# A change to a kernel

A Trainium2 kernel in Tile. Each change is traced through the code before it is run; then its result is given, and at the end why.

## The inputs

From the reference program:

~~~python
D_MODEL = 1024
BATCH = 1
SEQ = 2048
DEPTH = 1
N_MEM = 256
CONV_WIDTH = D_MODEL // 2
CONV_KERNEL = 31
RET_WIDTH = D_MODEL - CONV_WIDTH
RET_HEADS = 4
RET_HEAD_DIM = RET_WIDTH // RET_HEADS
RET_CHUNK = 128
ROPE_BASE = 10000.0
IN_COLS = 2 * CONV_WIDTH + 4 * RET_WIDTH
SPLITS = (CONV_WIDTH, 2 * CONV_WIDTH, 2 * CONV_WIDTH + RET_WIDTH,
          2 * CONV_WIDTH + 2 * RET_WIDTH, 2 * CONV_WIDTH + 3 * RET_WIDTH)
XATTN_HEADS = 4
XATTN_HEAD_DIM = D_MODEL // XATTN_HEADS
D_FF = 4 * D_MODEL
LN_EPS = 1e-5
DN_ALPHA = (2.0 * DEPTH) ** 0.25
DN_BETA = (8.0 * DEPTH) ** -0.25
kernel_name = "deepnorm_conformer_retention_hybrid"
_first_inputs = setup_inputs
_narrow_inputs = setup_inputs
~~~

The reference program's inputs, by name, type and shape:

~~~text
x: float32 [1, 2048, 1024]
mem: float32 [1, 256, 1024]
w_in: float32 [1, 1024, 3072]
conv_w: float32 [1, 31, 512]
conv_b: float32 [1, 512]
conv_ln_g: float32 [1, 512]
conv_ln_b: float32 [1, 512]
ret_gn_g: float32 [1, 512]
ret_gn_b: float32 [1, 512]
w_out: float32 [1, 1024, 1024]
ln1_g: float32 [1, 1024]
ln1_b: float32 [1, 1024]
w_xq: float32 [1, 1024, 1024]
w_xk: float32 [1, 1024, 1024]
w_xv: float32 [1, 1024, 1024]
w_xo: float32 [1, 1024, 1024]
ln2_g: float32 [1, 1024]
ln2_b: float32 [1, 1024]
w_up: float32 [1, 1024, 4096]
w_down: float32 [1, 4096, 1024]
ln3_g: float32 [1, 1024]
ln3_b: float32 [1, 1024]
~~~

## The kernel

This version passes the check below. Parts that the changes do not touch are left out, as marked.

~~~python
import math
from contextlib import ExitStack
import numpy as np
import concourse.bass as bass
import concourse.tile as tile
from concourse import mybir
from concourse.masks import make_identity
from concourse._compat import with_exitstack
F32 = mybir.dt.float32
F32R = mybir.dt.float32r
AF = mybir.ActivationFunctionType
ALU = mybir.AluOpType
PSUM = bass.MemoryType.PSUM
P = 128
D = 1024
S = 2048
KT = D // P
T = 1024
NH = S // T
# ... lines 20 to 23 left out
NMEM = 256
XH = 4
DFF = 4096
FT = DFF // P
NF = FT // 2
DEEP = 4
EPS = 1e-5
ALPHA = 2.0 ** 0.25
BUFS = {"V": 3, "W": 1, "X": 16, "Ya": 10, "Yb": 6, "Z": 8, "R": 4, "B": 2, "Ha": 2, "Hb": 3, "Hc": 3}
@with_exitstack
def hybrid_layer(ctx: ExitStack, tc: tile.TileContext, a: dict, out: bass.AP):
    nc = tc.nc
    sp = nc.sync
    ordered = {"pe": False, "rest": False}
    def follow(ins, other):
        tc.add_manual_dep(ins.ins, other.ins.name,
                          mybir.DependencyInfo(mybir.DependencyClass.NoSync, mybir.DependencyReason.DATA),
                          reason="order as written")
    class Engine:
        def __init__(self, eng, kind):
            self.eng, self.kind, self.last = eng, kind, None
        def __getattr__(self, name):
            fn = getattr(self.eng, name)
            def op(*args, **kw):
                ins = fn(*args, **kw)
                if ordered[self.kind]:
                    if self.last is not None:
                        follow(ins, self.last)
                    self.last = ins
                return ins
            return op
    pe = Engine(nc.tensor, "pe")
    dve, act, pool = (Engine(e, "rest") for e in (nc.vector, nc.scalar, nc.gpsimd))
    scratch = ctx.enter_context(tc.tile_pool(name="scratch", bufs=1, space=bass.MemoryType.DRAM))
    cu_d = scratch.tile([4, P, S], F32, name="cu_d")
# ... lines 59 to 64 stand in the diff
    const = ctx.enter_context(tc.tile_pool(name="const", bufs=1))
    small = ctx.enter_context(tc.tile_pool(name="small", bufs=4))
    slots = ctx.enter_context(tc.tile_pool(name="slots", bufs=1))
    psum = ctx.enter_context(tc.tile_pool(name="psum", bufs=1, space=PSUM))
    def sb(tag, shape, name, dtype=F32):
        return slots.tile(shape, dtype, name=name, tag=tag, bufs=BUFS[tag])
    def pp(name, cols=512):
        return psum.tile([P, cols], F32, name=name, tag="p", bufs=3)
    def pt_(name):
        return psum.tile([P, 512], F32, name=name, tag="t", bufs=1)
    def psm(name, cols=512):
        return psum.tile([P, cols], F32, name=name, tag="s", bufs=2)
    def pw(name):
        return psum.tile([P, 512], F32, name=name, tag="w", bufs=2)
    last_load = [None]
    def load(dst, src):
        i = sp.dma_start(dst, src)
        if last_load[0] is not None:
            follow(i, last_load[0])
        last_load[0] = i
        return i
# ... lines 86 to 92 left out
        pe.matmul(ps, lhsT=lhsT, rhs=rhs, start=start, stop=stop, **kw)
    def transpose(dst, src):
        pe.transpose(dst, src, ident)
    def passes(ps, lhi, llo, rhi, rlo, first, last, **kw):
        matmul(ps, lhi, rhi, first, False, **kw)
        matmul(ps, lhi, rlo, False, False, **kw)
        matmul(ps, llo, rhi, False, last, **kw)
    def run(units, hooks):
        hooks = sorted(hooks, key=lambda q: q[0])
        for i, unit in enumerate(units):
            while hooks and hooks[0][0] <= i:
                hooks.pop(0)[1]()
            unit()
        for _, fn in hooks:
            fn()
# ... lines 108 to 118 left out
    def lo_dve(lo, raw, hi):
        dve.tensor_tensor(lo, raw, hi.bitcast(F32), op=ALU.subtract)
# ... lines 121 to 125 left out
    def mean_rstd(src, width, st=None):
# ... lines 127 to 138 left out
    def norm_late(z, st=None):
        mv, rs = mean_rstd(z, D, st)
        nb = small.tile([P, 1], F32, name="nb", tag="nb")
        pool.tensor_scalar(nb, mv[:, 0:1], rs, -1.0, op0=ALU.mult, op1=ALU.mult)
        return lambda: act.activation(z, z, AF.Identity, scale=rs, bias=nb)
    def affine(z, g, b, dst, cut=512):
        for eng, sl in ((dve, slice(0, cut)), (pool, slice(cut, 1024)))[:1 if cut == D else 2]:
            eng.tensor_tensor(z[:, sl], z[:, sl], g[:, sl], op=ALU.mult)
            eng.tensor_tensor(z[:, sl], z[:, sl], b[:, sl], op=ALU.add)
        return sp.dma_start(dst, z)
    def layer_norm(z, g, b, dst):
        norm(z)
        return affine(z, g, b, dst)
    def layer_norm_last(z, g, b, dst, st):
# ... lines 153 to 155 left out
        sl = slice(704, 1024)
# ... lines 157 to 186 left out
        for _ in range(n):
# ... lines 188 to 196 left out
    def queue_conv(h, c, tb, u):
        state = {}
        o = tb * 512
        def first():
# ... lines 201 to 206 left out
        def last():
            tap(TAPS - 1)
            ev = sb("Z", [P, 512], "cev")
            act.copy(ev, state["acc"])
            t0 = h * T + o
# ... lines 212 to 219 left out
    def split_next():
        raw_ahead(fed[1] + 4)
        _, split, raw = feed[fed[1]]
        fed[1] += 1
        split(raw)
    def feed_x(h, tb, k):
        def go():
            raw = sb("R", [P, 2, 512], "xraw")
            t0 = h * T + tb * 512
# ... lines 229 to 231 left out
            hi = sb("X", [P, 2, 512], "xhi", F32R)
            lo = sb("X", [P, 2, 512], "xlo", F32R)
# ... lines 234 to 237 left out
    def feed_w(i, k):
        def go():
            raw = sb("R", [P, 2, 384], "wraw")
            _, c, part = groups[i]
# ... lines 242 to 244 left out
            hi = sb("Ya" if k < 6 else "Yb", [P, 2, 384], "whi", F32R)
            lo = sb("Ya" if k < 4 else "Yb", [P, 2, 384], "wlo", F32R)
# ... lines 247 to 252 left out
            raw = sb("R", [P, D], "worw")
# ... lines 254 to 256 left out
            hi = sb("X", [P, D], "wohi", F32R)
            lo = sb("X", [P, D], "wolo", F32R)
# ... lines 259 to 263 left out
    states = sb("Z", [P, 2, HEADS, P], "states")
# ... lines 265 to 269 left out
    def head_tile(h, hd, tt, wg, sg, gn, extra):
        xt = xall[h, tt // 4]
        tk = slice((tt % 4) * P, (tt % 4 + 1) * P)
        gi = h * (T // P) + tt
        aux = sb("Hc", [P, 4, P], "aux")
        act.dma_start(aux[:, 0:2, :], a["rope"][gi])
        ps = pp("pjh", 384)
        def unit(k):
            xh, xl = xt[k // 2]
            wh, wl = wg[k // 2]
            passes(ps, xh[:, k % 2, tk], xl[:, k % 2, tk], wh[:, k % 2, :], wl[:, k % 2, :], k == 0, k == KT - 1)
        run([lambda k=k: unit(k) for k in range(KT)], stages() + extra + taps(2 if (h, hd) == (NH - 1, 3) and tt > 3 else 4 if tt else 2, 8))
        qk4 = ps[:, 0:256].rearrange("p (g s d) -> p g s d", g=2, s=2)
        rab = sb("Ha", [P, 512], "rab")
# ... lines 284 to 289 left out
        vt = aux[:, 2, :]
        act.activation(vt, ps[:, 256:384], AF.Copy, scale=vsc[:, hd:hd + 1])
        qkb = sb("Hb", [P, 512], "qkb")
        qk, qkT = qkb[:, 0:256], qkb[:, 256:512]
        dve.tensor_tensor(qk, rab[:, 0:256], rab[:, 256:512], op=ALU.add)
        new, old = states[:, gi % 2, hd, :], states[:, (gi + 1) % 2, hd, :]
# ... lines 296 to 303 left out
        def s1():
            pt = pt_("pt")
# ... lines 306 to 314 left out
        def s2():
# ... lines 316 to 319 left out
        def s3():
# ... lines 321 to 340 left out
        def s5():
# ... lines 342 to 348 left out
            t0 = h * T + tb * 512
# ... lines 350 to 352 left out
    NT = S // P
# ... lines 354 to 363 left out
    def load_b(tt):
        if tt % 2 == 0:
            t0 = tt * P
            for nm, src in (("c", cu_d), ("r", rt_d)):
                blk[nm, tt] = blk[nm, tt + 1] = sb("Ya", [P, 4, 256], nm + "blk")
                load(blk[nm, tt], src[:, :, t0:t0 + 256].rearrange("c p t -> p c t"))
        xr = sb("Z", [P, D], "xr")
        load(xr, a["x"][tt * P:(tt + 1) * P, :])
        ready[tt] = [xr]
    def prep_b(tt, bank):
        cblk = blk.pop(("c", tt))
        tk = slice((tt % 2) * P, (tt % 2 + 1) * P)
        pt = bank("bt")
# ... lines 377 to 379 left out
    def prep_b1(tt):
        xr, pt, mv, rs = ready[tt]
# ... lines 382 to 384 left out
        hhi = sb("Yb", [P, KT, P], "hhi", F32R)
        hlo = sb("Yb", [P, KT, P], "hlo", F32R)
        z = sb("Ha", [P, CW], "z")
        dve.scalar_tensor_tensor(z, pt, mv[:, 0:1], clg, op0=ALU.subtract, op1=ALU.mult)
        dve.scalar_tensor_tensor(z, z, rs, clb, op0=ALU.mult, op1=ALU.add)
        th = sb("Hb", [P, CW], "thb")
        act.activation(th, z, AF.Tanh, scale=0.5)
# ... lines 392 to 396 left out
    def prep_b2(tt):
        xr, hhi, hlo, z, _ = ready[tt]
# ... lines 399 to 401 left out
        h2 = hhi[:, 0:4, :].rearrange("p c t -> p (c t)")
        l2 = hlo[:, 0:4, :].rearrange("p c t -> p (c t)")
        act.mul(h2, pb, 0.5)
        dve.scalar_tensor_tensor(l2, pb, 0.5, h2.bitcast(F32), op0=ALU.mult, op1=ALU.subtract)
    def out_b(tt, hooks):
        xr, hhi, hlo = ready.pop(tt)[:3]
        ps = [pp("po") for _ in range(2)]
        def unit(n, i):
            sl = slice(n * 512, (n + 1) * 512)
            k = order[i]
            whi, wlo = wout[k]
            passes(ps[n], hhi[:, k, :], hlo[:, k, :], whi[:, sl], wlo[:, sl], i == 0, i == KT - 1)
            if i == KT - 1:
                dve.scalar_tensor_tensor(xr[:, sl], xr[:, sl], ALPHA, ps[n], op0=ALU.mult, op1=ALU.add)
# ... lines 416 to 419 left out
        run([lambda q=q: unit(*q) for q in seq], hooks)
# ... lines 421 to 424 left out
    def tail_hooks(tt):
        hooks = {1: [(1, load_cln)], 5: [(1, lambda: prep_b(0, pp)), (7, lambda: prep_b1(0))],
# ... lines 427 to 431 left out
            raw = sb("R", [P, 4, NMEM], "mraw")
            load(raw, a["memT"][:, k:k + 4, :])
            hi = sb("Ya", [P, 4, NMEM], "mhi", F32R)
            lo = sb("Ya", [P, 4, NMEM], "mlo", F32R)
# ... lines 436 to 439 left out
        raw = sb("R", [P, D], "craw")
        load(raw, a[w][i])
        hi = sb(tag, [P, D], "chi", F32R)
        lo = sb(tag, [P, D], "clo", F32R)
# ... lines 444 to 460 left out
    for _ in range(2 * len(KP)):
# ... lines 462 to 464 left out
    for gi, (h, c, part) in enumerate(groups):
        wg = wq.pop(gi)
        if part == 0:
            u = sb("Z", [P, TAPS - 1 + T], "u")
# ... lines 469 to 472 left out
            sg = sb("Z", [P, T], "sg")
            for tb in range(2):
                ps = [pp("pj") for _ in range(3)]
                th = sb("Z", [P, 2, 512], "th")
# ... lines 477 to 490 left out
                at = 24 if gi == 0 and tb == 0 else 16
                hooks = stages() + taps(14 if tb == 0 else 15, 24) + [(at, gate_u)]
# ... lines 493 to 501 left out
        else:
            gn = {}
            for tt in range(T // P):
                last = h == NH - 1 and c == 3
                hooks = tail_hooks(tt) if last else []
# ... lines 507 to 511 left out
    for tt in range(NT):
        hooks = stages()
        if tt + 2 < NT:
            load_b(tt + 2)
        if tt == 0:
            for k in range(4):
                split_next()
            hooks = [(n - n // 3, fn) for n, fn in hooks]
            hooks += [(n, lambda: [fn() for _, fn in stages()]) for n in (9, 12, 15)]
            l1g, l1b = [bcast("B", [n], D)[0] for n in ("ln1_g", "ln1_b")]
            hooks += [(1, lambda: prep_b(1, pp)), (4, lambda: prep_b1(1)), (5, lambda: ready[1][4]())]
        if tt + 2 < NT:
            at = 2 if tt else 11
            hooks += [(at, lambda tt=tt: prep_b(tt + 2, pt_)), (at + 3, lambda tt=tt: prep_b1(tt + 2)),
                      (at + 4, lambda tt=tt: ready[tt + 2][4]())]
        if tt + 1 < NT:
            hooks.append((9, lambda tt=tt: prep_b2(tt + 1)))
        out_b(tt, hooks)
# ... lines 530 to 532 left out
        if tt == NT - 4:
            load_mem()
            cw.append(load_c("w_xk", 0, False))
        if tt == NT - 2:
            cw.append(load_c("w_xk", 1, True, "Ya"))
            cw.append(load_c("w_xk", 2, False, "Ya"))
    ordered["pe"] = False
    kvT = {}
    for nm, w in (("k", "w_xk"), ("v", "w_xv")):
        tl = []
        for ct in range(KT):
            if nm == "k" and ct < len(cw):
                hi, lo = cw[ct]
            else:
                hi, lo = load_c(w, ct, ct % 2)
            if ct % 4 == 0:
                tl.append((sb("Z", [P, 4, NMEM], "thi", F32R), sb("Z", [P, 4, NMEM], "tlo", F32R)))
            ps = pp("pc")
            for k in range(KT):
                mh, ml = mem[k // 4]
                c = slice(k * P, (k + 1) * P)
                passes(ps[:, :NMEM], hi[:, c], lo[:, c], mh[:, k % 4, :], ml[:, k % 4, :], k == 0, k == KT - 1)
            th, tlo = tl[-1][0][:, ct % 4, :], tl[-1][1][:, ct % 4, :]
# ... lines 556 to 568 stand in the diff
                for i in range(2):
                    k = 2 * hd + i
# ... lines 571 to 595 stand in the diff
            for i in range(2):
                ta, tb_ = vh[n][i]
                hi = sb(ta, [P, 512], "ohi", F32R)
                lo = sb(tb_, [P, 512], "olo", F32R)
                act.copy(hi, raws[i][:, sl])
                (lo_dve if i else lo_pool)(lo, raws[i][:, sl], hi)
                wt.append((hi, lo))
            for mt in range(2):
                ps = pp("pc")
                for i in range(2):
                    k = 2 * hd + i
# ... lines 607 to 687 stand in the diff
        if g:
            normed.pop(tt)
        h, j = tt // 8, tt % 8 // 2
        half = [slice(0, 512), slice(512, 1024)]
# ... lines 692 to 698 stand in the diff
            keep((1, 2)[g], x0[:, half[g]])
# ... lines 700 to 706 stand in the diff
        else:
            ts = pair[2]
            act.copy(x1[:, half[1]], pt)
            keep(3, x1[:, half[1]])
            dve.tensor_tensor(ts[:, half[1]], pt, ts[:, half[0]], op=ALU.subtract)
            dve.tensor_tensor(x1[:, half[0]], pt, x1[:, half[0]], op=ALU.subtract)
            keep(6, ts[:, half[1]])
# ... lines 714 to 738 stand in the diff
        raws[h, i, k] = sb(tag, [P, 2, 512], "er")
        eload(raws[h, i, k], xo_d[h][:, i - 1, k:k + 2, :])
    def x_split(h, i, k):
        raw = raws.pop((h, i, k))
        hi = sb(XTAG[i], [P, 2, 512], "ehi", F32R)
        lo = sb(XTAG[i], [P, 2, 512], "elo", F32R)
        act.copy(hi, raw)
        late(lambda: lo_dve(lo, raw, hi))
        xo.setdefault((h, i), []).append((hi, lo))
    wraws = {}
    wup = {}
    made = [0]
    def up_load(g):
        if g < UPS:
            a0, a1 = sb("R", [P, D], "ur0"), sb("R", [P, D], "ur1")
            eload(a0, a["w_up"][2 * (g % NF)])
            eload(a1, a["w_up"][2 * (g % NF) + 1])
            wraws[g] = [a0, a1, None]
    def up_make(g, i):
        if not 0 <= g < UPS:
            return
# ... lines 760 to 766 stand in the diff
            dve.tensor_tensor(a1[:, c0], a0[:, c0], a1[:, c0], op=ALU.subtract)
        elif i == 5:
            dve.tensor_tensor(a0[:, c1], a0[:, c1], w[2][:, c1], op=ALU.subtract)
        src = {1: a0[:, c0], 2: a0[:, c1], 3: a0[:, c1], 4: a1[:, c1]}.get(i)
        if src is None:
            src = {5: w[2][:, c0], 6: w[2][:, c1], 7: a1[:, c0]}[i]
        z = sb("B" if made[0] % 10 in (6, 7) else "Z", [P, 2, 512], "uo", F32R)
        made[0] += 1
        act.copy(z[:, 0, :], src)
        late(lambda: lo_dve(z[:, 1, :], src, z[:, 0, :]))
        wup[g, i] = z
        if i == 4:
            up_load(g + 2)
    draws = {}
    def dw_load(j):
        b0, b1 = sb("Ya", [P, D], "dr0"), sb("Ya", [P, D], "dr1")
        eload(b0, a["w_down"][2 * j])
        eload(b1, a["w_down"][2 * j + 1])
        draws[j] = b0, b1, sb("W", [P, 512], "ds")
    dn = [0]
    def dw_make(j, n):
        b0, b1, t2 = draws[j]
        i = (1, 5, 2, 6, 7, 4, 3)[n]
        if i == 5:
            dve.tensor_tensor(b0[:, c0], b0[:, c1], b0[:, c0], op=ALU.subtract)
        elif i == 6:
            dve.tensor_tensor(t2, b1[:, c1], b0[:, c0], op=ALU.subtract)
        elif i == 7:
            dve.tensor_tensor(b0[:, c1], b1[:, c1], b0[:, c1], op=ALU.subtract)
        elif i == 4:
            dve.tensor_tensor(b1[:, c0], b1[:, c0], t2, op=ALU.subtract)
        src = {1: b0[:, c0], 5: b0[:, c0], 2: b1[:, c0], 6: t2, 7: b0[:, c1], 4: b1[:, c0], 3: b1[:, c1]}[i]
        z = sb(("Yb", "Yb", "V")[dn[0] % 3], [P, 2, 512], "dw", F32R)
        dn[0] += 1
        act.copy(z[:, 0, :], src)
        def low():
# ... lines 803 to 810 stand in the diff
        for k in range(4):
            hi, lo = x[k // 2]
            sl = slice(k * P, (k + 1) * P)
            passes(ps, w[:, 0, sl], w[:, 1, sl], hi[:, k % 2, :], lo[:, k % 2, :], start and k == 0, k == 3,
                   skip_group_check=True)
    def quarters(t):
# ... lines 817 to 830 stand in the diff
            def go():
                act.activation(t, t, AF.Relu)
                act.activation(t, t, AF.Square)
                sp.dma_start(dst, t)
            tail.append(go)
        def add(c, f, tb, ps, snap):
            t, dst = h_tile(c, f, tb)
            dve.tensor_tensor(t, quarters(ps), quarters(snap), op=ALU.add)
            squares(t, dst)
        for n in range(7 * UPS + 7):
            g, u = n // 7, n % 7
            before = tail[:]
            del tail[:]
            if u == 0:
                last, c = c, None
                if g < UPS:
                    c = Chain()
                    c.g, c.h, c.f = g, g // NF, g % NF
            if c:
                if u == 0:
                    c.a = pp("ua")
                    up_product(c.a, c, 1, True)
                    c.s1 = snapshot(c.a)
                elif u == 1:
                    b = pw("ub")
                    up_product(b, c, 2, True)
                    add(c, 0, 0, b, c.s1)
                elif u == 3:
                    up_product(c.a, c, 6, False)
                    c.s2 = snapshot(c.a)
                elif u == 5:
                    c.c = psm("uc")
                    up_product(c.c, c, 7, True)
                elif u == 6:
                    up_product(c.a, c, 5, False)
                    c.s3 = snapshot(c.a)
            if last:
                if u == 0:
                    add(last, 1, 1, last.c, last.s3)
                elif u == 2:
                    up_product(last.a, last, 3, False)
                    t, dst = h_tile(last, 0, 1)
# ... lines 873 to 889 left out
        for fn in tail:
# ... lines 891 to 905 left out
        raw = {}
# ... lines 907 to 913 left out
        hraw[k] = raw, [sb(t, [P, DEEP, P], "hs") for t in tags[4:]]
    def h_sum(k, n):
        raw, (s1, s2, s4) = hraw[k]
# ... lines 917 to 924 left out
    def h_split(k, i):
        raw, (s1, s2, s4) = hraw[k]
        src = {1: raw[0, 0], 2: raw[1, 0], 3: s4, 4: raw[1, 1], 5: s1, 6: s2, 7: raw[0, 1]}[i]
# ... lines 928 to 939 left out
        for tt in (2 * q, 2 * q + 1):
            z = sb("V" if (h, tt) == (1, 4) else "Z", [P, D], "acc")
            eload(z, x2_d[h * T + tt * P:h * T + (tt + 1) * P, :])
            acc[h, tt] = z
    def down_product(c, ps, i, start):
        z = hops.pop((c.k, i))
        for j in range(DEEP):
            w = wdn[c.k + j, i]
            passes(ps, z[:, 0, j, :], z[:, 1, j, :], w[:, 0, :], w[:, 1, :], start and j == 0, j == DEEP - 1,
                   skip_group_check=True)
# ... lines 950 to 959 left out
    class Norm:
        def __init__(self, z, g, b, dst):
            self.z, self.g, self.b, self.dst = z, g, b, dst
        def stats(self):
            self.mv, self.rs = mean_rstd(self.z, D)
        def finish(self):
            z = self.z
            dve.scalar_tensor_tensor(z, z, self.mv[:, 0:1], self.g, op0=ALU.subtract, op1=ALU.mult)
            dve.scalar_tensor_tensor(z, z, self.rs, self.b, op0=ALU.mult, op1=ALU.add)
            sp.dma_start(self.dst, z)
# ... lines 970 to 972 left out
    l3 = []
    def down_all():
        last = None
        carry = []
        for k in range(DOWN):
# ... lines 978 to 984 left out
            for h, tt, u in NORMS.get(k, ()):
                t0 = h * T + tt * P
# ... lines 987 to 994 left out
            def after(u, i):
# ... lines 996 to 1005 left out
                if k == 2 and u == 0:
                    l3.extend(bcast("B", [n], D)[0] for n in ("ln3_g", "ln3_b"))
                flush()
                for fn in todo[u]:
                    fn()
            c.a = pp("da")
# ... lines 1012 to 1014 left out
            b = pw("db")
# ... lines 1016 to 1018 left out
            if last:
                down_product(last, last.a, 3, False)
                add_to(last, 0, 1, last.a)
# ... lines 1022 to 1025 left out
            if last:
                down_product(last, last.c, 4, False)
                add_to(last, 1, 0, last.c)
            after(4, 4)
            c.c = psm("dc")
# ... lines 1031 to 1034 left out
            add_to(c, 1, 1, c.a)
            after(6, 5)
            last = c
        down_product(last, last.c, 4, False)
        add_to(last, 1, 0, last.c)
        t0 = T + 7 * P
        o = Norm(acc[1, 7], l3[0], l3[1], out[t0:t0 + P, :])
        o.stats()
        z = acc[1, 6]
        st = half_stats(z, None, 0)
        o.finish()
        down_product(last, last.a, 3, False)
# ... lines 1047 to 1119 stand in the diff
            put(n0 - 3, lambda j=j: dw_load(j))
            for q, o in enumerate((0, 1, 3, 4, 5, 6, 7)):
                put(n0 + o, lambda j=j, q=q: dw_make(j, q))
    b0 = 7 * (NF - 1)
    for i, n in ((1, 0), (2, 1), (6, 3), (7, 5), (5, 6), (3, 9), (4, 11)):
        for q, k in enumerate((0, 2)):
            tag = {0: "V", 1: "Ya", 2: "Yb"}[(2 * TURN.index(i) + q) // 2 % 3]
            put(b0 + max(n - 2, 0), lambda i=i, k=k, tag=tag: x_load(1, i, k, tag))
            put(b0 + n + 1 + q, lambda i=i, k=k: x_split(1, i, k))
    def first_hidden():
        h_load(0, ["R", "R", "Yb", "Yb", "B", "B", "W"])
    def sums():
        for n in range(4):
            last_sum.append(h_sum(0, n))
    e0 = 7 * (UPS - 1)
    put(e0 - 7, lambda: [w_load(f, 1) for f in range(DEEP)])
    put(e0 - 2, first_hidden)
    for n, i in ((0, 2), (1, 6), (3, 7), (5, 5)):
        put(e0 + n, lambda i=i: [w_load(f, i) for f in range(DEEP)])
    put(e0 + 2, sums)
    put(e0 + 3, lambda: h_split(0, 1))
    put(e0 + 4, lambda: h_split(0, 2), lambda: load_acc(0, 0))
    put(e0 + 5, lambda: h_split(0, 6))
    put(e0 + 6, lambda: h_split(0, 7))
# ... lines 1144 to 1150 stand in the diff
    f32 = np.float32
    half = HD // 2
    inv = np.power(f32(10000.0), -np.linspace(0.0, 1.0, half, dtype=f32)).astype(f32)
    ang = (np.arange(S, dtype=f32)[:, None] * inv[None, :]).astype(f32)
    c, s = np.cos(ang).astype(f32), np.sin(ang).astype(f32)
    rope = np.stack([np.concatenate([c, c], 1), np.concatenate([-s, s], 1)], 1)
    rope = np.ascontiguousarray(rope.reshape(S // P, P, 2, HD))
    i = np.arange(P, dtype=np.float64)
    mask = (i[None, :] >= i[:, None]).astype(f32)
    lg = np.log1p(-2.0 ** (-5.0 - np.arange(HEADS, dtype=np.float64)))
    vsc = np.exp(-lg[None, :] * (i[:, None] + 1.0)).astype(f32)
# ... lines 1162 to 1167 left out
def kernel(**inputs):
# ... lines 1169 to 1171 left out
    def tiles(w, cols):
        return w.reshape(KT, P, -1, cols).transpose(2, 1, 0, 3)
    w_in = v["w_in"][0].reshape(KT, P, 6, 4, P)
    groups = [w_in[:, :, [0, 1, 5], c] for c in range(4)] + [w_in[:, :, [2, 3, 4], c] for c in range(4)]
    lay = {
        "x": v["x"][0],
        "xT": v["x"][0].T.reshape(KT, P, S).transpose(1, 0, 2),
        "memT": v["mem"][0].T.reshape(KT, P, NMEM).transpose(1, 0, 2),
        "w_in": np.stack([g.transpose(1, 0, 2, 3).reshape(P, KT, 384) for g in groups]),
# ... lines 1181 to 1184 left out
        "w_out": v["w_out"][0].reshape(KT, P, D),
        "w_xq": v["w_xq"][0].T.reshape(KT, P, D),
        "w_xk": tiles(v["w_xk"][0], P).reshape(KT, P, D),
        "w_xv": tiles(v["w_xv"][0], P).reshape(KT, P, D),
        "w_xo": v["w_xo"][0].reshape(KT, P, D),
        "w_up": tiles(v["w_up"][0], P).reshape(FT, P, D),
        "w_down": v["w_down"][0].reshape(FT, P, D),
# ... lines 1192 to 1206 left out
~~~

## The check

Each version is built for the chip and then run in the instruction-level simulator with its race detector on. The run must end, and the outputs must be finite and agree with the reference within bounds. A version can fail by a data race, a semaphore race, a deadlock, NaN or inf, wrong values, a read of memory that it has not written, or a refusal by the build. The simulator fills memory that was never written with NaN and refuses most reads of bytes that still belong to an earlier tile. Tile gives a tile its slot at its first write; tiles of one tag take their slots in the order in which the code first writes them, while other ready work may be reordered; a deadlock over slots is found when the kernel is built. The race detector takes semaphore waits and drains, with what follows from them, as order. Queue order serves between TensorE's matmuls and transposes, except in the row-tile case below; on another engine it does not order a compute instruction's write after an earlier compute instruction's read, whatever the distance. It also counts as data races, when nothing orders them, two engines on one PSUM bank and 32-partition quadrant, reads included; two matmuls from different row tiles of one tiling mode into one bank and quadrant; and two Pool instructions in which different Q7 cores both read or both write the same 16 partitions, the cores being counted from each operand's start partition. A wait on an engine's compute instruction covers its earlier compute instructions. Most reads of SBUF or PSUM bytes last written under another tensor's name are refused, padding included.

## Change 1, to the kernel above

~~~diff
--- before.py
+++ after.py
@@ -59,6 +59,8 @@
     rt_d = scratch.tile([4, P, S], F32, name="rt_d")
     x1_d = scratch.tile([S, D], F32, name="x1_d")
     x2_d = scratch.tile([S, D], F32, name="x2_d")
+    pr_d = scratch.tile([S, D], F32, name="pr_d")
+    vo_d = [[scratch.tile([P, 2, 512], F32, name=f"vo_d{k}_{i}") for i in range(7)] for k in range(4)]
     xo_d = [scratch.tile([P, 7, 4, 512], F32, name=f"xo_d{h}") for h in range(NH)]
     h_d = [scratch.tile([P, 4, 2, 2, NF, P], F32, name=f"h_d{h}") for h in range(NH)]
     wdo_d = [[scratch.tile([P, 2, 512], F32, name=f"wdo_d{f}_{i}") for i in range(7)] for f in range(FT // 2)]
@@ -556,13 +558,16 @@
             act.copy(th, ps[:, :NMEM])
             lo_dve(tlo, ps[:, :NMEM], th)
         kvT[nm] = tl
+    XTAG = {1: "X", 2: "X", 6: "X", 7: "X", 5: "Ya", 3: "Ya", 4: "Yb"}
+    def dtag(i, n):
+        return XTAG[i] if i != 4 else ("Ya", "Yb")[n]
     qk_t = {}
+    keep = {}
+    ktag = {0: ["Ha", "Ha", "Hb", "Hb"], 1: ["Hb", "Hc", "Hc", "Hc"]}
     for hd in range(XH):
         wt = [load_c("w_xq", 2 * hd + i, i) for i in range(2)]
         n, o = hd // 2, slice((hd % 2) * NMEM, (hd % 2 + 1) * NMEM)
         for fp in range(KT // 2):
-            if hd % 2 == 0:
-                qk_t[fp, n] = (sb("X", [P, 2, 512], "qkh", F32R), sb("X", [P, 2, 512], "qkl", F32R))
             ps = pp("pc").rearrange("p (f m) -> p f m", f=2)
             for f in range(2):
                 fs = slice((2 * fp + f) * P, (2 * fp + f + 1) * P)
@@ -571,25 +576,46 @@
                     kh, kl = kvT["k"][k // 4]
                     passes(ps[:, f, :], wt[i][0][:, fs], wt[i][1][:, fs], kh[:, k % 4, :], kl[:, k % 4, :],
                            i == 0, i == 1)
-            qh, ql = qk_t[fp, n]
-            act.copy(qh[:, :, o], ps)
-            lo_dve(ql[:, :, o], ps, qh[:, :, o])
-    vo = []
-    def vo_tile(name):
-        i = 2 * len(vo) + (name == "vol")
-        return sb("Ya" if i < 10 else "Yb", [P, D], name, F32R)
+            q = fp % 2
+            def split_q(i, src):
+                if (i, q) not in qk_t:
+                    qk_t[i, q] = [sb(dtag(i, q), [P, 2, 512], nm, F32R) for nm in ("qkh", "qkl")]
+                qh, ql = qk_t[i, q]
+                act.copy(qh[:, :, o], src)
+                lo_dve(ql[:, :, o], src, qh[:, :, o])
+            if n == 0:
+                raw = keep[hd, fp] = sb(ktag[hd][fp], [P, 2, NMEM], "qkr")
+                act.copy(raw, ps)
+                split_q(1 if fp < 2 else 2, ps)
+            elif fp < 2:
+                t1 = keep[hd - 2, fp]
+                b12 = keep[hd, fp] = sb("V", [P, 2, NMEM], "qkb")
+                act.copy(b12, ps)
+                dve.tensor_tensor(t1, ps, t1, op=ALU.subtract)
+                split_q(5, t1)
+            else:
+                t1, b12, b21 = keep[hd - 2, fp - 2], keep[hd, fp - 2], keep[hd - 2, fp]
+                t2 = sb("W", [P, 2, NMEM], "qkt")
+                dve.tensor_tensor(t2, ps, t1, op=ALU.subtract)
+                dve.tensor_tensor(b12, ps, b12, op=ALU.subtract)
+                split_q(3, ps)
+                split_q(6, t2)
+                split_q(7, b12)
+                dve.tensor_tensor(b21, b21, t2, op=ALU.subtract)
+                split_q(4, b21)
+    def split_v(k, i, src):
+        z = sb("Yb", [P, 2, 512], "vw", F32R)
+        act.copy(z[:, 0, :], src)
+        lo_dve(z[:, 1, :], src, z[:, 0, :])
+        sp.dma_start(vo_d[k][i - 1], z.bitcast(F32))
     vh = [[("Ha", "Ha"), ("Hb", "Hc")], [("Hb", "Hb"), ("Hc", "Hc")]]
+    vkeep = {}
     for hd in range(XH):
         raws = []
         for i in range(2):
             raw = sb("R", [P, D], "oraw")
             load(raw, a["w_xo"][2 * hd + i])
             raws.append(raw)
-        outs = []
-        for mt in range(2):
-            t = (vo_tile("voh"), vo_tile("vol"))
-            vo.append(t)
-            outs.append(t)
         for n in range(2):
             sl = slice(n * 512, (n + 1) * 512)
             wt = []
@@ -607,81 +633,49 @@
                     th, tl = kvT["v"][k // 4]
                     ms = slice(mt * P, (mt + 1) * P)
                     passes(ps, th[:, k % 4, ms], tl[:, k % 4, ms], wt[i][0], wt[i][1], i == 0, i == 1)
-                act.copy(outs[mt][0][:, sl], ps)
-                lo_dve(outs[mt][1][:, sl], ps, outs[mt][0][:, sl])
-    stage = {}
-    probs = {}
-    def d_load(tt):
-        xr = sb("Z", [P, D], "xd")
-        load(xr, x1_d[tt * P:(tt + 1) * P, :])
-        stage[tt] = xr
-    def d_in(tt, g):
-        if g == 0:
-            hi = sb("R", [P, KT, P], "dhi", F32R)
-            lo = sb("R", [P, KT, P], "dlo", F32R)
-            stage[tt] = (stage[tt], hi, lo)
-        xr, hi, lo = stage[tt]
-        pt = (pt_ if g else psm)("dt")
-        for c in range(4):
-            o = (g * 4 + c) * P
-            transpose(pt[:, c * P:(c + 1) * P], xr[:, o:o + P])
-        hs = hi[:, g * 4:(g + 1) * 4, :].rearrange("p c t -> p (c t)")
-        act.copy(hs, pt)
-        lo_dve(lo[:, g * 4:(g + 1) * 4, :].rearrange("p c t -> p (c t)"), pt, hs)
-    def d_score(tt, n, ps, hooks):
-        xr, hi, lo = stage[tt]
-        def unit(k):
-            qh, ql = qk_t[k // 2, n]
-            passes(ps, hi[:, k, :], lo[:, k, :], qh[:, k % 2, :], ql[:, k % 2, :], k == 0, k == KT - 1)
-        run([lambda k=k: unit(k) for k in range(KT)], hooks)
-    def d_soft(tt, n, ps, pr, mx, sm):
-        h2 = slice(2 * n, 2 * n + 2)
-        dve.tensor_reduce(mx[:, h2], ps.rearrange("p (h m) -> p h m", h=2), op=ALU.max,
-                          axis=mybir.AxisListType.X)
-        dve.tensor_scalar(mx[:, h2], mx[:, h2], -1.0 / 16.0, None, op0=ALU.mult)
-        for i in range(2):
-            hd = 2 * n + i
-            ms = slice(hd * NMEM, (hd + 1) * NMEM)
-            act.activation(pr[:, ms], ps[:, i * NMEM:(i + 1) * NMEM], AF.Exp, scale=1.0 / 16.0,
-                           bias=mx[:, hd:hd + 1], accum_out=sm[:, hd:hd + 1])
-        dve.reciprocal(sm[:, h2], sm[:, h2])
-        for i in range(2):
-            hd = 2 * n + i
-            ms = slice(hd * NMEM, (hd + 1) * NMEM)
-            dve.tensor_scalar(pr[:, ms], pr[:, ms], sm[:, hd:hd + 1], None, op0=ALU.mult)
-    ph = [[("Ha", "Ha"), ("Hb", "Hb")], [("Hb", "Hc"), ("Hc", "Hc")]]
-    def d_probs(tt, g):
-        pr, parts = probs[tt]
-        pt = (psm if g else pt_)("dp")
-        for c in range(4):
-            o = (g * 4 + c) * P
-            transpose(pt[:, c * P:(c + 1) * P], pr[:, o:o + P])
-        ta, tb_ = ph[tt % 2][g]
-        hi = sb(ta, [P, 512], "phi", F32R)
-        lo = sb(tb_, [P, 512], "plo", F32R)
-        act.copy(hi, pt)
-        lo_dve(lo, pt, hi)
-        parts.append((hi, lo))
-    def d_out(tt, hooks=()):
-        xr = stage.pop(tt)[0]
-        parts = probs.pop(tt)[1]
-        ps = [pp("po") for _ in range(2)]
-        def unit(n, k):
-            sl = slice(n * 512, (n + 1) * 512)
-            hi, lo = parts[k // 4]
-            c = slice((k % 4) * P, (k % 4 + 1) * P)
-            passes(ps[n], hi[:, c], lo[:, c], vo[k][0][:, sl], vo[k][1][:, sl], k == 0, k == KT - 1)
-            if k == KT - 1:
-                dve.scalar_tensor_tensor(xr[:, sl], xr[:, sl], ALPHA, ps[n], op0=ALU.mult, op1=ALU.add)
-        run([lambda q=(n, k): unit(*q) for n in range(2) for k in range(KT)], list(hooks))
-        normed[tt] = xr
-        if tt < NT - 2:
-            return layer_norm(xr, l2g, l2b, x2_d[tt * P:(tt + 1) * P, :])
+                k = (2 * hd + mt) % 4
+                if hd < 2 and n == 0:
+                    vkeep[k] = sb("Z", [P, 2, 512], "vk")
+                    act.copy(vkeep[k][:, 0, :], ps)
+                    split_v(k, 1, ps)
+                elif hd < 2:
+                    act.copy(vkeep[k][:, 1, :], ps)
+                    dve.tensor_tensor(vkeep[k][:, 0, :], ps, vkeep[k][:, 0, :], op=ALU.subtract)
+                    split_v(k, 5, vkeep[k][:, 0, :])
+                elif n == 0:
+                    vkeep[k, 2] = sb("V", [P, 512], "vk2")
+                    act.copy(vkeep[k, 2], ps)
+                    split_v(k, 2, ps)
+                else:
+                    t2 = sb("W", [P, 512], "vt")
+                    dve.tensor_tensor(t2, ps, vkeep[k][:, 0, :], op=ALU.subtract)
+                    dve.tensor_tensor(vkeep[k][:, 1, :], ps, vkeep[k][:, 1, :], op=ALU.subtract)
+                    split_v(k, 3, ps)
+                    split_v(k, 6, t2)
+                    split_v(k, 7, vkeep[k][:, 1, :])
+                    dve.tensor_tensor(vkeep[k, 2], vkeep[k, 2], t2, op=ALU.subtract)
+                    split_v(k, 4, vkeep[k, 2])
+    TURN = [1, 2, 6, 7, 5, 3, 4]
+    UPS = NH * NF
+    c0, c1 = slice(0, 512), slice(512, 1024)
+    waiting = []
+    def late(fn):
+        flush()
+        waiting.append(fn)
+    def flush():
+        while waiting:
+            waiting.pop(0)()
+    class Chain:
+        pass
+    def snapshot(ps):
+        t = sb("Hb", [P, 512], "sn")
+        act.copy(t, ps)
+        return t
     normed = {}
     pair = {}
     def x2_turn(tt, g):
         xr = normed[tt]
-        pt = (pt_ if g else psm)("xt")
+        pt = psm("xt")
         for c in range(4):
             o = (g * 4 + c) * P
             transpose(pt[:, c * P:(c + 1) * P], xr[:, o:o + P])
@@ -692,7 +686,7 @@
         def keep(i, t):
             sp.dma_start(xo_d[h][:, i - 1, :, j * P:(j + 1) * P], t.rearrange("p (k t) -> p k t", k=4))
         if g == 0:
-            pair[tt % 2] = sb("V" if tt < NT - 2 else "Ya", [P, D], "xv")
+            pair[tt % 2] = sb("V", [P, D], "xv")
         x0 = pair[0]
         if tt % 2 == 0:
             act.copy(x0[:, half[g]], pt)
@@ -700,7 +694,7 @@
             return
         x1 = pair[1]
         if g == 0:
-            ts = pair[2] = sb("V" if tt < NT - 2 else "Yb", [P, D], "xs")
+            ts = pair[2] = sb("V", [P, D], "xs")
             act.copy(x1[:, half[0]], pt)
             dve.tensor_tensor(ts[:, half[0]], pt, x0[:, half[0]], op=ALU.subtract)
             keep(5, ts[:, half[0]])
@@ -714,25 +708,7 @@
             keep(7, x1[:, half[0]])
             pool.tensor_tensor(x0[:, half[1]], x0[:, half[1]], ts[:, half[1]], op=ALU.subtract)
             keep(4, x0[:, half[1]])
-    first_load = [True]
-    def eload(dst, src):
-        i = load(dst, src)
-        if first_load[0]:
-            follow(i, stores[NT - 4])
-            first_load[0] = False
-        return i
-    TURN = [1, 2, 6, 7, 5, 3, 4]
-    XTAG = {1: "X", 2: "X", 6: "X", 7: "X", 5: "Ya", 3: "Ya", 4: "Yb"}
-    UNIT = [1, 2, 3, 6, 4, 7, 5]
-    UPS = NH * NF
-    c0, c1 = slice(0, 512), slice(512, 1024)
-    waiting = []
-    def late(fn):
-        flush()
-        waiting.append(fn)
-    def flush():
-        while waiting:
-            waiting.pop(0)()
+    eload = load
     xo = {}
     raws = {}
     def x_load(h, i, k, tag):
@@ -760,7 +736,7 @@
         w = wraws[g]
         a0, a1 = w[:2]
         if i == 6:
-            w[2] = sb("V", [P, D], "us")
+            w[2] = sb("V" if g > 1 else "Yb", [P, D], "us")
             dve.tensor_tensor(w[2][:, c0], a1[:, c0], a1[:, c1], op=ALU.add)
             dve.tensor_tensor(w[2][:, c1], w[2][:, c0], a0[:, c0], op=ALU.subtract)
         elif i == 7:
@@ -803,8 +779,6 @@
             lo_dve(z[:, 1, :], src, z[:, 0, :])
             sp.dma_start(wdo_d[j][i - 1], z.bitcast(F32))
         late(low)
-    class Chain:
-        pass
     def up_product(ps, c, i, start):
         w = wup.pop((c.g, i))
         x = xo[c.h, i]
@@ -817,14 +791,10 @@
         return t.rearrange("p (q t) -> p q t", q=4)
     def h_tile(c, f, tb):
         return sb("Hc" if f == tb else "Ha", [P, 4, P], "hs"), h_d[c.h][:, :, f, tb, c.f, :]
-    def snapshot(ps):
-        t = sb("Hb", [P, 512], "sn")
-        act.copy(t, ps)
-        return t
     def up_all(at, ahead):
         order = [1, 2, 3, 4, 6, 7, 5]
         stream = [(m // 7 - (order[m % 7] in (3, 4)), order[m % 7]) for m in range(7 * UPS + 7)]
-        nextop = [5]
+        nextop = [2]
         tail = []
         last = c = None
         def squares(t, dst):
@@ -1047,73 +1017,254 @@
         add_to(last, 0, 1, last.a)
         t0 = T + 6 * P
         layer_norm_last(z, l3[0], l3[1], out[t0:t0 + P, :], half_stats(z, st, 1))
-    for tt in range(3):
-        d_load(tt)
-    for tt in range(2):
-        for g in range(2):
-            d_in(tt, g)
+    PAIRS = NT // 2
+    GROUPS = 2 * PAIRS
+    rows = {}
+    hop = {}
+    lsum = {}
+    vop = {}
+    def row_load(G):
+        for r in range(2):
+            z = sb("Z", [P, D], "xd")
+            t0 = (2 * (G % PAIRS) + r) * P
+            load(z, (x1_d if G < PAIRS else pr_d)[t0:t0 + P, :])
+            for g in range(2):
+                rows[G, r, g] = z[:, g * 512:(g + 1) * 512]
+    def half_load(G, r, g):
+        z = rows[G, r, g] = sb("Hb", [P, 512], "ph")
+        t0 = (2 * (G % PAIRS) + r) * P
+        load(z, pr_d[t0:t0 + P, g * 512:(g + 1) * 512])
+    def v_load(i):
+        vop[i] = []
+        for k in range(4):
+            z = sb(dtag(i, k // 2), [P, 2, 512], "vw", F32R)
+            load(z.bitcast(F32), vo_d[k][i - 1])
+            vop[i].append((z[:, 0, :], z[:, 1, :]))
+    def make(G, i, src=None):
+        tag = "R" if i in (1, 2, 6, 7) else "Yb" if i != 4 or G % 2 else "V" if G < PAIRS else "Z"
+        z = hop[G, i] = sb(tag, [P, 2, 512], "dm", F32R)
+        if src is None:
+            src = lsum[G, i]
+        act.copy(z[:, 0, :], src)
+        late(lambda: lo_dve(z[:, 1, :], src, z[:, 0, :]))
+    def piece(G, n):
+        r, g = ((0, 0), (1, 0), (1, 1), (0, 1))[n]
+        src = rows.pop((G, r, g))
+        flush()
+        pt = (pw if n % 2 else pt_)("dt")
+        for c in range(4):
+            transpose(pt[:, c * P:(c + 1) * P], src[:, c * P:(c + 1) * P])
+        if n == 0:
+            r11 = lsum[G, 0] = sb("Ha", [P, 512], "l11")
+            act.copy(r11, pt)
+            make(G, 1, pt)
+        elif n == 1:
+            lsum[G, 7] = sb("Hc", [P, 512], "l7")
+            dve.tensor_tensor(lsum[G, 7], lsum[G, 0], pt, op=ALU.subtract)
+            lsum[G, 8] = sb("Ha", [P, 512], "l21")
+            act.copy(lsum[G, 8], pt)
+        elif n == 2:
+            lsum[G, 5] = sb("Hc", [P, 512], "l5")
+            dve.tensor_tensor(lsum[G, 5], lsum[G, 8], pt, op=ALU.add)
+            make(G, 4, pt)
+            lsum[G, 6] = sb("Hc", [P, 512], "l6")
+            dve.tensor_tensor(lsum[G, 6], lsum[G, 5], lsum[G, 0], op=ALU.subtract)
+        else:
+            lsum[G, 3] = sb("W", [P, 512], "l3")
+            dve.tensor_tensor(lsum[G, 3], pt, lsum[G, 6], op=ALU.subtract)
+            make(G, 2, pt)
+    def d_product(ps, c, i, start):
+        z = hop.pop((c.G, i))
+        for k in range(4):
+            sl = slice(k * P, (k + 1) * P)
+            if c.G < PAIRS:
+                h, l = (t[:, k % 2, :] for t in qk_t[i, k // 2])
+            else:
+                h, l = vop[i][k]
+            passes(ps, z[:, 0, sl], z[:, 1, sl], h, l, start and k == 0, k == 3, skip_group_check=True)
+    class Norm2:
+        def __init__(self, tt):
+            self.tt = tt
+        def stats(self):
+            self.late = norm_late(normed[self.tt])
+        def finish(self):
+            self.late()
+            affine(normed[self.tt], l2g, l2b, x2_d[self.tt * P:(self.tt + 1) * P, :], 256)
+    xr = {}
+    def xr_load(G):
+        for r in range(2):
+            tt = 2 * (G % PAIRS) + r
+            z = sb("Z", [P, D], "xr")
+            load(z, x1_d[tt * P:(tt + 1) * P, :])
+            xr[tt] = z
+    def residual(c, r, n, ps, first):
+        tt = 2 * (c.G % PAIRS) + r
+        z = xr[tt][:, n * 512:(n + 1) * 512]
+        if first:
+            dve.scalar_tensor_tensor(z, z, ALPHA, ps, op0=ALU.mult, op1=ALU.add)
+        else:
+            dve.tensor_tensor(z, z, ps, op=ALU.add)
+        normed[tt] = xr[tt]
+    def soft(c, r, n, src, n0, put):
+        pr = c.pr[r]
+        mx = small.tile([P, 2], F32, name="mx", tag="mx")
+        sm = small.tile([P, 2], F32, name="sm", tag="sm")
+        dve.tensor_reduce(mx, src.rearrange("p (h m) -> p h m", h=2), op=ALU.max, axis=mybir.AxisListType.X)
+        dve.tensor_scalar(mx, mx, -1.0 / 16.0, None, op0=ALU.mult)
+        ms = [slice((2 * n + i) * NMEM, (2 * n + i + 1) * NMEM) for i in range(2)]
+        def exps():
+            for i in range(2):
+                act.activation(pr[:, ms[i]], src[:, i * NMEM:(i + 1) * NMEM], AF.Exp, scale=1.0 / 16.0,
+                               bias=mx[:, i:i + 1], accum_out=sm[:, i:i + 1])
+        def scale():
+            dve.reciprocal(sm, sm)
+            for i in range(2):
+                dve.tensor_scalar(pr[:, ms[i]], pr[:, ms[i]], sm[:, i:i + 1], None, op0=ALU.mult)
+            c.left[r] -= 1
+            if not c.left[r]:
+                t0 = (2 * c.G + r) * P
+                sp.dma_start(pr_d[t0:t0 + P, :], pr)
+        put(n0 + 1, exps)
+        put(n0 + 2, scale)
+    def d_all(at):
+        def put(n, fn):
+            at.setdefault(n, []).append(fn)
+        last = c = None
+        for n in range(7 * GROUPS + 5):
+            G, u = n // 7, n % 7
+            first = at.pop(n, [])
+            if u == 0:
+                last, c = c, None
+                if G < GROUPS:
+                    c = Chain()
+                    c.G = G
+                    c.pr, c.left = [None, None], [2, 2]
+            one = c and G < PAIRS
+            if c:
+                if u == 0:
+                    c.a = pp("da")
+                    d_product(c.a, c, 1, True)
+                    if one:
+                        c.s1 = snapshot(c.a)
+                    else:
+                        residual(c, 0, 0, c.a, True)
+                elif u == 1:
+                    b = pw("db")
+                    d_product(b, c, 2, True)
+                    if one:
+                        c.pr[0] = sb("Z", [P, D], "pr")
+                        dve.tensor_tensor(c.pr[0][:, :512], b, c.s1, op=ALU.add)
+                        soft(c, 0, 0, c.pr[0][:, :512], n, put)
+                    else:
+                        residual(c, 0, 0, b, False)
+                elif u == 3:
+                    d_product(c.a, c, 6, False)
+                    if one:
+                        c.s2 = snapshot(c.a)
+                    else:
+                        residual(c, 1, 0, c.a, True)
+                elif u == 5:
+                    c.c = psm("dc")
+                    d_product(c.c, c, 7, True)
+                    if not one:
+                        residual(c, 1, 1, c.c, True)
+                elif u == 6:
+                    d_product(c.a, c, 5, False)
+                    if one:
+                        c.s3 = snapshot(c.a)
+                    else:
+                        residual(c, 1, 1, c.a, False)
+            if last:
+                old = last.G < PAIRS
+                if u == 0 and old:
+                    last.pr[1] = sb("Z", [P, D], "pr")
+                    dve.tensor_tensor(last.pr[1][:, 512:], last.c, last.s3, op=ALU.add)
+                    soft(last, 1, 1, last.pr[1][:, 512:], n, put)
+                elif u == 2:
+                    d_product(last.a, last, 3, False)
+                    if old:
+                        soft(last, 0, 1, last.a, n, put)
+                    else:
+                        residual(last, 0, 1, last.a, True)
+                elif u == 4:
+                    d_product(last.c, last, 4, False)
+                    if old:
+                        dve.tensor_tensor(last.pr[1][:, :512], last.c, last.s2, op=ALU.add)
+                        soft(last, 1, 0, last.pr[1][:, :512], n, put)
+                    else:
+                        residual(last, 1, 0, last.c, False)
+            for fn in first:
+                fn()
+            for fn in at.pop(n, []):
+                fn()
+        for n in sorted(at):
+            for fn in at[n]:
+                fn()
+    row_load(0)
+    for n in range(4):
+        piece(0, n)
+    for i in (6, 7, 5, 3):
+        make(0, i)
+    flush()
+    row_load(1)
     l2g, l2b = [bcast("B", [n], D)[0] for n in ("ln2_g", "ln2_b")]
-    stores = {}
-    ordered["pe"] = True
-    def norm2(tt):
-        return Norm(normed[tt], l2g, l2b, x2_d[tt * P:(tt + 1) * P, :])
-    ETAG = ["R", "R", "Z", "Z"]
-    for tt in range(NT + 1):
-        ph0 = [(3, lambda: d_probs(tt - 1, 0)), (5, lambda: d_probs(tt - 1, 1))] if tt else []
-        out_hooks = []
-        if tt < NT:
-            pr = sb("Z", [P, D], "pr")
-            sm = small.tile([P, XH], F32, name="sm", tag="sm")
-            mx = small.tile([P, XH], F32, name="mx", tag="mx")
-            ps = pw("psc")
-            d_score(tt, 0, ps, ph0)
-            d_soft(tt, 0, ps, pr, mx, sm)
-            ps = pw("psc")
-            hooks = []
-            if tt + 3 < NT:
-                d_load(tt + 3)
-            if tt + 2 < NT:
-                hooks = [(3, lambda: d_in(tt + 2, 0)), (5, lambda: d_in(tt + 2, 1))]
-            d_score(tt, 1, ps, hooks)
-            if tt == NT - 1:
-                ordered["rest"] = True
-            d_soft(tt, 1, ps, pr, mx, sm)
-            probs[tt] = (pr, [])
-            if tt == NT - 1:
-                up_load(0)
-                parts = [(i, k) for i in TURN for k in (0, 2)]
-                for n in range(4):
-                    x_load(0, *parts[n], ETAG[n])
-                def part(n, more=None):
-                    x_split(0, *parts[n])
-                    if more:
-                        x_load(0, *parts[n + 4], more)
-                out_hooks = [(2, lambda: part(0, "R")), (5, lambda: part(1, "R")), (8, lambda: part(2, "Z")),
-                             (10, lambda: part(3, "Z")), (11, lambda: d_probs(tt, 0)),
-                             (13, lambda: d_probs(tt, 1)), (14, lambda: part(4, "V"))]
-        if 2 <= tt < NT:
-            out_hooks += [(4, lambda: x2_turn(tt - 2, 0)), (7, lambda: x2_turn(tt - 2, 1))]
-        if tt == NT:
-            n14 = norm2(NT - 2)
-            out_hooks = [(1, n14.stats), (2, lambda: part(5, "V")), (4, n14.finish), (6, lambda: up_make(0, 1)),
-                         (8, lambda: part(6, "Z")), (9, lambda: up_make(0, 2)), (11, lambda: part(7)),
-                         (13, lambda: up_make(0, 6))]
-        if tt >= 1:
-            stores[tt - 1] = d_out(tt - 1, out_hooks)
-    flush()
-    n15 = norm2(NT - 1)
+    ordered["pe"] = ordered["rest"] = True
     at = {}
     def put(n, *fns):
         at.setdefault(n, []).extend(fns)
-    put(0, n15.stats, lambda: x2_turn(NT - 2, 0), lambda: part(8))
-    put(1, n15.finish, lambda: x2_turn(NT - 2, 1), lambda: part(9))
-    put(2, lambda: x_load(0, *parts[11], "V"), lambda: part(10))
-    put(3, lambda: up_load(1), lambda: x_load(0, *parts[12], "V"))
-    put(4, lambda: part(11), lambda: x_load(0, *parts[13], "Z"))
-    put(5, lambda: part(12))
-    put(6, lambda: part(13))
-    put(7, lambda: x2_turn(NT - 1, 0))
-    put(8, lambda: x2_turn(NT - 1, 1))
+    for G in range(GROUPS - 1):
+        n0, X = 7 * G, G + 1
+        for n in range(4):
+            put(n0 + n, lambda X=X, n=n: piece(X, n))
+        for n, i in ((4, 6), (5, 7), (6, 5), (7, 3)):
+            put(n0 + n, lambda X=X, i=i: make(X, i))
+        if X + 1 <= PAIRS:
+            put(n0 + 4, lambda X=X: row_load(X + 1))
+        elif X + 1 < GROUPS:
+            for n, q in enumerate(((0, 0), (1, 0), (1, 1))):
+                put(n0 + 4 + n, lambda X=X, q=q: half_load(X + 1, *q))
+            put(n0 + 8, lambda X=X: half_load(X + 1, 0, 1))
+        if X >= PAIRS:
+            put(n0 + 4, lambda X=X: xr_load(X))
+    for n, i in ((0, 1), (1, 2), (3, 6), (5, 7), (6, 5), (9, 3), (11, 4)):
+        put(7 * (PAIRS - 1) + n, lambda i=i: v_load(i))
+    for G in range(PAIRS, GROUPS - 1):
+        n0, tt = 7 * G, 2 * (G - PAIRS)
+        o = [Norm2(tt), Norm2(tt + 1)]
+        put(n0 + 9, o[0].stats)
+        put(n0 + 10, o[0].finish)
+        put(n0 + 11, o[1].stats)
+        put(n0 + 12, o[1].finish)
+        if G < GROUPS - 2:
+            for n, q in enumerate(((0, 0), (0, 1), (1, 0), (1, 1))):
+                put(n0 + 14 + n, lambda tt=tt, q=q: x2_turn(tt + q[0], q[1]))
+    parts = [(i, k) for i in TURN for k in (0, 2)]
+    def part(n):
+        return lambda: x_split(0, *parts[n])
+    def part_load(n, tag):
+        return lambda: x_load(0, *parts[n], tag)
+    n0 = 7 * (GROUPS - 1)
+    put(n0, part_load(0, "Z"), part_load(1, "R"))
+    put(n0 + 3, part(0), part(1), lambda: up_load(0), part_load(2, "Z"))
+    put(n0 + 4, part_load(3, "Z"), part_load(4, "Z"))
+    put(n0 + 5, part(2), part_load(5, "Z"))
+    put(n0 + 6, part(3), part(4), lambda: x2_turn(NT - 4, 0), part_load(6, "R"))
+    put(n0 + 9, part(5), lambda: x2_turn(NT - 4, 1), lambda: up_make(0, 1), part_load(7, "R"), part_load(8, "Z"))
+    n14, n15 = Norm2(NT - 2), Norm2(NT - 1)
+    put(n0 + 10, n14.stats)
+    put(n0 + 11, lambda: up_make(0, 2), lambda: x2_turn(NT - 3, 0), part(6), lambda: x2_turn(NT - 3, 1), n14.finish)
+    d_all(at)
+    flush()
+    at = {}
+    put(0, n15.stats, part(7), part_load(9, "Z"))
+    put(1, n15.finish, part(8))
+    put(2, lambda: x2_turn(NT - 2, 0), part_load(10, "Z"))
+    put(3, lambda: x2_turn(NT - 2, 1), lambda: up_load(1), part(9))
+    put(4, lambda: x2_turn(NT - 1, 0), part_load(11, "Z"))
+    put(5, lambda: x2_turn(NT - 1, 1), part(10))
+    put(6, part(11), part_load(12, "Z"), part_load(13, "Z"))
+    put(8, part(12))
+    put(9, part(13))
     for start, end, jobs in ((14, 105, range(8)), (119, 203, range(8, 16))):
         for m, j in enumerate(jobs):
             n0 = start + (end - start) * m // 8
@@ -1144,7 +1295,7 @@
     put(e0 + 7, lambda: h_split(0, 5))
     put(e0 + 9, lambda: h_split(0, 3))
     put(e0 + 11, lambda: h_split(0, 4))
-    up_all(at, lambda n: 4 if n < 7 else 6 if n < 14 else 8)
+    up_all(at, lambda n: 3 if n < 3 else 4 if n < 7 else 6 if n < 14 else 8)
     h_load(1, ["Hb", "Hb", "Hb", "Ha", "Hc", "Hc", "Hc"])
     down_all()
 def _constants():
~~~

### Trace

1. The hunks in order.
 - DRAM scratch gains `pr_d` and `vo_d`.
 - The score operand becomes seven products `qk_t[i, q]` (tags X, Ya, Yb), with `keep` in Ha/Hb/Hc/V and `t2` in W.
 - The value operand goes through `split_v` (Yb) into `vo_d`, with `vkeep` in Z/V and `t2` in W.
 - The old per-tile attention goes. `late`, `Chain`, `snapshot` move up; `x2_turn` uses only `psm` and tag V; `eload = load`.
 - `us` uses Yb for g ≤ 1; `nextop` becomes 2.
 - New `piece`, `make`, `d_product`, `soft`, `residual`, `d_all` and their schedule; a new hand-over to `up_all`.

2. Algebra. Scores: `dve.tensor_tensor(t1, ps, t1, op=ALU.subtract)` gives B12−B11 (op 5). `t2` = B22−op5 (op 6), `b12` = B22−B12 (op 7), `b21 - t2` is op 4. The left side has A21+A22 (`l5`), minus A11 (`l6`), A11−A21 (`l7`), A12−`l6` (`l3`). Outputs: 1+2; 1+6+5+3; 1+6+7+4; 1+6+5+7. `s1`, `s2`, `s3` and the running `c.a`, `c.c` give exactly these, and the four `residual` targets each get one `first=True`. The values agree.

3. Operand slots. X: ops 1, 2, 6, 7 times two q times hi/lo = 16 of 16. Ya: ops 5 and 3 take 8, op 4 with q=0 takes 2, so 10 of 10. Yb: 2 for op 4, q=1. Raw `keep`: Ha 2, Hb 3, Hc 3, all exactly full, and V holds at most the two `qkb` of one head plus the next one. `kvT` k and v fill 8 Z; the k half is released before the four `vkeep` tiles take its place. The tag of `load_c` is defaulted in a left-out line.

4. Who writes `vo_d` and `pr_d`? `split_v` is reached for i = 1, 5, 2, 3, 6, 7, 4 and k = 0..3, so all 28 tiles are stored. `pr_d` rows are stored when `c.left[r]` reaches 0, two softs per row. `row_load(8)` at step 46 reads pair 0, stored by step 13. All 16 row blocks precede their readers.

5. Left operands, R (4). `make(G+1, 1)` at 7G follows product 1 of G at 7G. Op 2 is made at 7G+3 after use at +1; op 6 at +4 after +3; op 7 at +5 after +5. Never more than 4. Yb: op 3 up to 2, op 5 one, odd op 4 up to 2; at u0 2+1+1, at u2 1+1+2, so 4, and with the two fixed operand tiles 6 of 6. Even op 4 takes at most 2 V.

6. Deferred low parts. Can a PSUM tile be wanted before its `lo_dve` is issued? Tag t: `piece` n=0 defers, n=1 starts with `flush()`; n=2 is flushed by n=3. Tag w, n=3: `make(X, 6)` one step later flushes it before the next `db`. At 7(G+1), `make(X, 3)` precedes `piece(X+1, 0)` in the list, so `l3` in W is freed before its successor at +3. Closed.

7. Z (8). Pass one: rows 2, `pr` at most 3. Pass two: `xr(G)` lives from 7(G−1)+4 to the `x2_turn`s at 7(G+2)+1 (first tile) and 7(G+2)+3 (second), giving 5 at u2 and u3, plus two even op-4 tiles there: 7 of 8. The next `xr_load` at u4 follows both the turn at u3 and the product at u4. Step 60, at the seam: `pr` 2, op-4 1, `xr` 4 = 7.

8. Hb (3) at the seam is tight. `s2(7)` is written at step 52 and read until 60. `half_load(9, 0, 0)` is at 53, `(1, 0)` at 54, and `c.s3 = snapshot(c.a)` at 55 finds all three taken. Is this a deadlock? The first release is half (0, 0), read only by the four transposes of `piece(9, 0)` at step 56, later in the code. Those are on PE, whose order is independent of ACT. Before them PE has product 1 of G=8, needing `make(8, 1)` (step 49), `v_load(1)` (49) and a second `pp` bank, which is free, since only `c.a(7)` holds one.

9. The same transposes need the single t bank. Its last user `piece(8, 2)` has its ACT copy at 51 and its low part at 52, both before `s3`. The loads needed, `half (0, 0)` included, precede the blocked `half_load(9, 1, 1)` in the load chain. So PE passes step 56, the slot frees, `s3` is copied. The overwrite of `c.a` by product 3 is at 58, later on PE. A stall, with no cycle. Later groups take no snapshots, and half (0, 1) is loaded at +8, after `piece` 0 released a slot.

10. `v_load`: op 1 at 49 follows product 1 of G=7; op 3 at 58 and op 4 at 60 follow the delayed products of G=7 at u2 and u4. Their first uses are 56, 65 and 67. Each load reads its own stored tile through a tracked tensor.

11. PSUM: `c.c` plus one `xt` fill the two s banks; the next `c.c` at u5 comes after product 4 at u4 and its readers. `pp` holds one or two. No engine pair shares a live bank except in accesses to the same tile, which Tile serializes.

12. Hand-over from step 105. Z at 105: 6 `xr`, one op 4, `part_load(0)` = 8. At 110: 4 `xr`, raws 2, 3, 4, 5 = 8, op 4 having been consumed at 109. At 114 the turn of tile 12 is listed before `part_load(8, "Z")`. R at 108: op 7, raw 1, two `up_load` tiles = 4; raw 1's low part is flushed at 110, before the R load at 111. Tile 14's last residual is at 114, `n14.stats` at 115; tile 15's is at 116, `n15.stats` afterwards.

13. `up_all`: ops 1 and 2 are already made, which matches `nextop = [2]`; ops 3 and 4 of group −1 return early. x op 5 is split at 1 and 3, used at 6; op 3 at 5 and 6, used at 9; op 4 at 8 and 9, used at 11. Yb there: four x tiles plus at most one `us`, so at most 5 of 6. B receives `uo` only after several makes, past `n15.finish` at 1.

14. Legality: each DVE instruction has at most one PSUM input; Pool operands (`nb`, `affine`) are SBUF. New tiles are at most 4 KiB per partition, in tags already holding such tiles, and Ha/Hb/Hc/W/`small` keep 2 KiB or less. `at` is rebound after `d_all` returns, so the later `put` fills the new dictionary. `UNIT` is deleted; no printed line uses it.

15. Weighing. No certain fault appears. The riskiest new access is the write of `s3` at step 55, which waits for a later instruction; the four transposes of `piece(9, 0)`, which depend on nothing behind ACT, close it. Several tags are exactly full, so a deadlock is the main residual risk. A pass is expected.

Verdict before the run: it passes the check (chance of passing: 75 in 100).

### Result

The version passed the check.

## Why change 1 passed

A near version deadlocked:

~~~text
DeadlockException: Deadlock detected!
Tile dt_9170 (needed by I-9171, InstMatmult from kernel.py::48) is waiting for a slot of tag 't' of pool 'psum' (bufs=1); all of that tag's slots are held by dt_9133.
If the tiles on a line above must be live at the same time, raise bufs= for their tag or give some of them another tag.
  line 1353, in kernel: with tile.TileContext(nc) as tc:
~~~

From that version to this one:

~~~diff
--- before.py
+++ after.py
@@ -1051,4 +1051,5 @@
         r, g = ((0, 0), (1, 0), (1, 1), (0, 1))[n]
         src = rows.pop((G, r, g))
+        flush()
         pt = (pw if n % 2 else pt_)("dt")
         for c in range(4):
~~~

The tight place is PSUM tag "t", which has one slot (`bufs=1`). `piece` fills it at n=0, and `make(G, 1, pt)` puts off its `lo_dve` read through `late`. At n=2 `pt_("dt")` needs the same slot.

The added `flush()` before `pt = (pw if n % 2 else pt_)("dt")` issues that read at n=1. Without it, the next flush is the one inside `make(G, 4, pt)`, after the n=2 transposes and after the `l5` add that reads them. With `ordered["rest"]` set, DVE keeps written order, so the read follows the `l5` add. That add needs the transposes, and the transposes need the slot that the read holds.

The message names this pair: `dt_9170` waits for 't', held by `dt_9133`. If tiles and instructions share one counter, as the ids suggest, the 37 between them fits `piece(1, 0)` and `piece(1, 2)` in `d_all`, with product 2 between. The four opening `piece(0, n)` calls come before the ordering is switched on; two `dt` tiles there would lie closer, so they are likely not the pair.

The rule, that a slot frees only after every access to its tile, fits the code's tags and the message.

On a chip. No chip run of this version is shown, and a pass in the simulator leaves that open.

The trace in hindsight. The forecast was right. Step 6 decided it: it asked whether a PSUM tile is wanted before its deferred `lo_dve` is issued, and closed tag t with "n=1 starts with `flush()`", the line the near version lacks. 

Step 15 ranked the `s3` wait in Hb as riskiest. The recount of steps 52 to 57 agrees with steps 8 and 9, and the pass settles that stall and the full Z, R and Yb tags as no deadlock. The near run shows tag t was at least as tight.

Step 13 leans on left-out lines of `up_all` for the use of op 4 at 11 and for when B receives `uo`; step 3 leaves the default tag of `load_c` unseen.

To carry over. When a read of a PSUM tile is deferred and its tag has one slot, check that the deferred read is issued before the next tile of that tag is first written, especially where engine order is pinned as written.
